# A change to a kernel

A Trainium2 kernel in raw Bass. Each change is traced through the code before it is run; then its result is given, and at the end why.

## The inputs

From the reference program:

~~~python
D_MODEL = 1024
BATCH = 1
SEQ = 256
DEPTH = 1
SSM_HEADS = 16
SSM_HEAD_DIM = 64
SSM_WIDTH = SSM_HEADS * SSM_HEAD_DIM
SSM_GROUPS = 2
SSM_STATE = 128
CONV_WIDTH = 4
CHUNK = 128
CONV_DIM = SSM_WIDTH + 2 * SSM_GROUPS * SSM_STATE
ATT_HEADS = 16
ATT_HEAD_DIM = 64
ATT_WIDTH = ATT_HEADS * ATT_HEAD_DIM
Q_BLOCK = 128
MIX_WIDTH = SSM_WIDTH + ATT_WIDTH
D_FF = 4 * D_MODEL
SPLITS = [SSM_WIDTH,
          SSM_WIDTH + CONV_DIM,
          SSM_WIDTH + CONV_DIM + SSM_HEADS,
          SSM_WIDTH + CONV_DIM + SSM_HEADS + ATT_WIDTH,
          SSM_WIDTH + CONV_DIM + SSM_HEADS + 2 * ATT_WIDTH,
          SSM_WIDTH + CONV_DIM + SSM_HEADS + 3 * ATT_WIDTH]
IN_COLS = SPLITS[-1] + ATT_HEADS
DEEPNORM_ALPHA = (2.0 * DEPTH) ** 0.25
DEEPNORM_BETA = (8.0 * DEPTH) ** -0.25
LN_EPS = 1e-5
RMS_EPS = 1e-5
DEPTH_2 = 2
N_MIXERS = 4
N_MEM = 256
EPS = 1e-6
NEG = -1e30
D_FF_2 = ((8 * D_MODEL // 3 + 255) // 256) * 256
POOL_WINDOWS = (2, 4, 8, 16)
NSA_HEADS = 16
def setup_inputs(seed=0):
    out = dict(first_inputs(seed))
    for name, value in second_inputs(seed + 1).items():
        if name != "x":
            out[name + "_2"] = value
    return out
def setup_inputs(seed=0):
    import zlib
    import numpy as np
    out = dict(_drawn_inputs(seed))
    spreads = {}
    factors = {'b_ada': 3.237,
     'conv_b': 8.0,
     'ssm_norm_w': 3.103,
     'attn_norm_w': 3.121,
     'ln1_b': 5.349,
     'ln2_b': 5.633,
     'ffn1_norm_2': 5.324,
     'mix_norm_2': 3.997,
     'xattn_norm_2': 8.0,
     'mem_norm_2': 8.0,
     'ffn2_norm_2': 6.377,
     'pool_b_2': 3.204,
     'nsa_cmp_pos_2': 2.68,
     'final_norm_2': 2.804}
    for name, (base, spread) in spreads.items():
        noise = np.random.default_rng([zlib.crc32(name.encode()), seed]).standard_normal(out[name].shape)
        drawn = base * np.exp(spread * noise) if base else spread * noise
        out[name] = __import__('jax').numpy.asarray(drawn.astype(out[name].dtype))
    for name, factor in factors.items():
        out[name] = (out[name] * factor).astype(out[name].dtype)
    return out
~~~

## The kernel

This version passes the check below. Parts that the changes do not touch are left out, as marked.

~~~python
from contextlib import ExitStack
import concourse.bass as bass
from concourse import mybir
F32 = mybir.dt.float32
F32R = mybir.dt.float32r
ACT = mybir.ActivationFunctionType
ALU = mybir.AluOpType
AX = mybir.AxisListType
P = 128
S = 256
D = 1024
KC = D // P
# ... lines 13 to 29 left out
_WIDTHS = [("b_ada", 48), ("conv_w", 48), ("conv_b", 12), ("ssm_w", 8), ("attn_w", 8),
           ("ln1_g", 8), ("ln1_b", 8), ("ln2_g", 8), ("ln2_b", 8), ("ffn1", 16), ("mix", 16),
           ("xattn", 16), ("mem", 16), ("ffn2", 16), ("pool_b", 8), ("pool_s", 8), ("final", 8),
# ... lines 33 to 49 left out
_FAMILIES = {
    "att": ([("fox", 32), ("xa0", 8), ("ns", 32), ("nw", 32), ("xa1", 8)],
            {k: None for k in ("qk", "l", "p", "tp", "pt", "pv")} | {"o": 4}),
    "res": ([("wout", 1), ("ln1", 1), ("ffout", 1), ("ln2", 1), ("f1out0", 1), ("pool", 1), ("xo0", 1),
             ("f2out0", 1), ("f1out1", 1), ("no", 1), ("xo1", 1), ("f2out1", 1)],
            {"hi": 8, "lo": 8, "sq": 8, "acc": 8, "mean": 1, "root": 1}),
    "ffn": ([("ffin", 16), ("f1in0", 22), ("f2in0", 22), ("f1in1", 22), ("f2in1", 22)],
            {k: None for k in ("sg", "h", "hi", "lo")}),
    "mix": ([("ssmt", 1), ("foxt", 1), ("xa0t", 1), ("nsat", 1), ("xa1t", 1)],
            {"y": 1, "tr": 4, "tev": 4, "hi": 8, "lo": 8}),
}
_ODD = {("wout", "hi"): 0, ("wout", "lo"): 0, ("wout", "sq"): 0,
        ("ln1", "sq"): 0, ("ln1", "acc"): 0, ("ln1", "mean"): 0, ("ln1", "root"): 0,
        ("ffout", "hi"): 0, ("ffout", "lo"): 0, ("ffout", "sq"): 0, ("ffin", "sg"): 0,
        ("f1out0", "hi"): 0, ("f1out0", "lo"): 0, ("f2out1", "hi"): 0, ("f2out1", "lo"): 0,
# ... lines 65 to 74 left out
        self.name, self.slots, self.size, self.n0, self.j0 = name, slots, size, n0, j0
# ... lines 76 to 85 left out
def build(nc, w, xT_d, memT_d, par_d, rows_d, cond_d, out_d):
# ... lines 87 to 90 left out
    with ctx:
        def sb(name, shape, dt=F32, stack=ctx):
            return stack.enter_context(nc.sbuf_tensor(name, shape, dt))
        def sem(name):
            return ctx.enter_context(nc.semaphore(name))
# ... lines 96 to 102 left out
        memN = sb("memN", [P, KC, S])
        par = sb("par", [P, NPAR])
        rows = sb("rows", [P, 64])
# ... lines 106 to 117 left out
        R = sb("R", [P, S])
# ... lines 119 to 132 left out
        tok = {n: sb("tok_" + n, [P, 2, 32]) for n in ("v", "mag", "e", "den", "y", "y2", "poly", "sp")}
# ... lines 134 to 156 left out
        cond = place("cond", [P, D], F32, 8)
# ... lines 158 to 161 left out
        T8 = place("T8", [P, KC, S], F32, 64)
# ... lines 163 to 170 left out
        mh = place("mh", [P, KC, S], F32R, 48)
        ml = place("ml", [P, KC, S], F32R, 56)
# ... lines 173 to 180 left out
        kT = place("kT", [P, KC, S], F32, 24)
        V = place("V", [P, 2, D], F32, 48)
        ks = place("ks", [P, 2, G_KV, S], F32, 24)
        kw = place("kw", [P, 2, G_KV, S], F32, 32)
        kz = [place(f"kz{b}", [P, KC, S], F32, (24, 56)[b]) for b in range(2)]
        vs = place("vs", [P, 2, 256], F32, 48)
        vw = place("vw", [P, 2, 256], F32, 50)
        Z = place("Z", [P, G_KV, S], F32, 52)
        bk = place("bk", [P, CMP_J, G_KV, NCMP], F32, 56)
        bk_hi = [place(f"bk_hi{b}", [P, CMP_J, 60], F32R, 60 + 8 * b) for b in range(2)]
        bk_lo = [place(f"bk_lo{b}", [P, CMP_J, 60], F32R, 64 + 8 * b) for b in range(2)]
        Xk = place("Xk", [P, KC, S], F32, 40)
        Xv = place("Xv", [P, 2, D], F32, 8)
        LC = place("LC", [P, 2, H * NCMP], F32, 52)
        HX = place("HX", [P, 2, HB], F32, 54)
        VB = place("VB", [P, 512], F32, 56)
        GH = [place(f"GH{b}", [GB, 256], F32, 58 + b) for b in range(2)]
        wa = place("wa", [P, KC, S], F32, 16)
        wb = place("wb", [P, KC, S], F32, 24)
        arena = sb("arena", [P, 80 * 256])
        def pb(name):
            return ctx.enter_context(nc.psum_tensor(name, [P, 512], F32))
        G = [pb(f"G{b}") for b in range(2)]
        L = [pb(f"L{b}") for b in range(2)]
        T = [pb(f"T{b}") for b in range(2)]
        O = [pb(f"O{b}") for b in range(2)]
        sems = {}
        def q(name):
            key = SHARED[name][0] if name in SHARED else name.replace(".", "_")
            if key not in sems:
                sems[key] = sem(key)
            return sems[key]
        def nth(name, count):
            return (SHARED[name][1] if name in SHARED else 0) + count
        s_load = [sem(f"s_load{b}") for b in range(RING)]
        s_hi = sem("s_hi")
        s_lo = sem("s_lo")
        s_mm = sem("s_mm")
# ... lines 219 to 224 stand in the diff
        def mod_buffer(k):
            if k < MOD_FIRST:
                return mod_w[k % 4], (k % 4, 16 * (k // 4 + 1))
            k -= MOD_FIRST
            return mod_w2[k % 2], (4 + k % 2, 16 * (k // 2 + 1))
        beside_slots = {"fox": [("wouta", 0), ("wouta", 1), ("wouta", 2)],
                        "ns": [("xk1", 2), ("xk1", 3), ("xv1", 0)], "nw": [("xv1", 1), ("xv1", 2)]}
        def mem_out(name, slot):
            return Xk[:, 2 * slot:2 * slot + 2, :] if name == "xk1" else Xv[:, :, slot * 256:(slot + 1) * 256]
        def window_sums(own, eng, c0, c1, turns):
            src = T8
            for g, dst in enumerate(turns):
                w_, c = 1 << g, slice(max(c0, 2 * g), c1)
                own(eng.tensor_copy(dst[:, c, 0:w_], src[:, c, 0:w_]))
                own(eng.tensor_tensor(dst[:, c, w_:S], src[:, c, w_:S], src[:, c, 0:S - w_], ALU.add))
                src = dst
        def window_means(own, eng, g):
            dst, c = (wa, wb)[g % 2], slice(2 * g, 2 * g + 2)
            own(eng.tensor_tensor(dst[:, c, 0:16], dst[:, c, 0:16], bc(icnt[:, g, :].unsqueeze(1), [P, 2, 16]), ALU.mult))
            own(eng.tensor_scalar(dst[:, c, 16:S], dst[:, c, 16:S], 1.0 / (2 << g), None, ALU.mult))
            own(eng.tensor_tensor(dst[:, c, :], dst[:, c, :], T8[:, c, :], ALU.subtract))
        def xbc_slot(slot):
            return (slot + 4) % 6
        def pc(name, k=0):
            return par[:, COL[name] + k:COL[name] + k + 1]
        def bc(ap, shape):
            return ap.broadcast_to(shape)
        class Chain:
            def __init__(self, eng, name):
                self.eng, self.sem, self.n = eng, q(name), 0
            def __call__(self, ins):
                self.n += 1
                ins.then_inc(self.sem, 1)
                self.eng.wait_ge(self.sem, self.n)
        def taken(eng, j, i=0, groups=4):
            eng.wait_ge(s_ev[j % 2], j // 2 + 1 + i * (groups // 2))
        def all_taken(eng, j):
            for back in (1, 2):
                taken(eng, j - back)
        def tiles2(bank):
            return bank[:, :].rearrange("p (f c) -> p f c", f=2)
        def h8(ap):
            return ap.rearrange("p (h d) -> p h d", h=8)
        block = ctx.enter_context(nc.Block())
        @block.sync
# ... lines 270 to 277 stand in the diff
                    sp.wait_ge(s_mm, n - RING + 1 + i * RING)
                sp.dma_start(raw[n % RING][:, 0:s.size], w[s.name][slot + i * RING]).then_inc(s_load[n % RING], 16)
            for s in st.values():
                turns = s.slots // RING
                if s.name == "dtf":
                    all_taken(sp, st["xv0"].j0)
                    sp.dma_start(mem_kv[0], kT[:]).then_inc(s_spill, 16)
                if s.name == "xo0":
                    sp.wait_ge(s_mm, st["f1out0"].n0 + 16)
                    sp.wait_ge(s_spill, 32)
                    sp.dma_start(Xk[:], mem_kv[0]).then_inc(s_back, 16)
                    sp.dma_start(Xv[:], mem_kv[1]).then_inc(s_back, 16)
                if turns >= 2:
                    with sp.Fori(0, turns) as i:
                        for slot in range(RING):
# ... lines 293 to 298 stand in the diff
                        all_taken(sp, st["dtf"].j0)
                        sp.dma_start(mem_kv[1], V0[:]).then_inc(s_spill, 16)
            for ft in range(KC):
                sp.wait_ge(q("final"), ft + 1)
                sp.dma_start(out_d[:, ft, :], T8[:, ft, :]).then_inc(s_out, 16)
            sp.wait_ge(s_out, 16 * KC)
        @block.tensor
        def _(pe):
            mm = nc.tensor.matmul
            def mm3(out, l_hi, l_lo, r_hi, r_lo, start, stop):
                mm(out, l_hi, r_hi, start=start, stop=False)
                mm(out, l_hi, r_lo, start=False, stop=False)
                return mm(out, l_lo, r_hi, start=False, stop=stop)
            def slot_begins(s, slot, j, i, groups):
                pe.wait_ge(s_lo, s.n0 + slot + 1 + i * RING)
                if j is not None and j >= 2:
                    pe.wait_ge(s_ev[j % 2], j // 2 + i * (groups // 2))
            def gemm_a(s, slot, j, x_h, x_l, kn=KC, nf=2, k0=0, start=True, stop=True, cols=S,
                       ready=None, i=0, groups=4):
                n = s.n0 + slot
                slot_begins(s, slot, j if start else None, i, groups)
                wh = w_hi[n % RING][:, 0:kn * nf * P].rearrange("p (k f c) -> p k f c", k=kn, f=nf)
                wl = w_lo[n % RING][:, 0:kn * nf * P].rearrange("p (k f c) -> p k f c", k=kn, f=nf)
                for f in range(nf):
                    for k in range(kn):
                        if ready and f == 0:
                            pe.wait_ge(q(ready), nth(ready, k + 1))
                        last = mm3(G[j % 2][:, f * S:f * S + cols], wh[:, k, f, :], wl[:, k, f, :],
                                   x_h[:, k0 + k, 0:cols], x_l[:, k0 + k, 0:cols],
                                   start and k == 0, stop and k == kn - 1)
                last.then_inc(s_mm, 1)
            def gemm_b(s, slot, j, x_h, x_l, width=256, ready=None, k0=0):
                n = s.n0 + slot
                slot_begins(s, slot, j, 0, 4)
                wh = w_hi[n % RING][:, 0:KC * width].rearrange("p (k c) -> p k c", k=KC)
                wl = w_lo[n % RING][:, 0:KC * width].rearrange("p (k c) -> p k c", k=KC)
                for t in range(2):
                    for k in range(KC):
# ... lines 337 to 374 left out
            def mean8(name, bank, ready=None):
                for k in range(KC):
                    if ready:
                        pe.wait_ge(q(ready), k + 1)
                    last = mm(bank[:, 0:S], ones_d[:], T8[:, k, :], start=k == 0, stop=k == KC - 1)
# ... lines 380 to 429 left out
            pe.wait_ge(q("mem.acc"), 1)
            mm(L[1][:, 0:S], ones_d[:], T8[:, 0, :], start=True, stop=True).then_inc(q("mem.var"), 1)
            for slot in range(4):
                gemm_a(st["xk0"], slot, st["xk0"].j0 + slot, mh, ml, ready="mem0.lo" if slot == 0 else None)
            for slot in range(4):
                gemm_b(st["xv0"], slot, st["xv0"].j0 + slot, mh, ml)
            gemm_b(st["dtf"], 0, st["dtf"].j0, x_hi, x_lo, width=32, ready="h0.lo")
# ... lines 437 to 518 left out
            attention("fox", H, HD, lambda t: P * (t + 1), qk_fox, lambda h, c: V[:, c, h * HD:(h + 1) * HD],
                      lambda step: share("fox", step, hid_hi, hid_lo, ready="ssmt.lo"))
# ... lines 521 to 523 left out
            for slot in range(4):
                gemm_a(s, slot, s.j0 + slot, hid_hi, hid_lo, k0=8, ready="foxt.lo" if slot == 0 else None)
# ... lines 526 to 552 left out
            ffn_in(st["ffin"], "ln1.lo")
            ffn_out(st["ffout"], "ffin.lo", HID1, 2)
            mean("ffout", L[0])
            mean8("ffout", L[1], "ffout.sq8")
            def ffn(l, f, before):
                ffn_in(st[f"f{f}in{l}"], before + ".lo", lambda: mean(before, L[0]))
                ffn_out(st[f"f{f}out{l}"], f"f{f}in{l}.lo", HID2, 1)
            def xattn(l, before):
                name = f"xa{l}"
                j = {x: st[f"x{x}{l}"].j0 for x in "qo"}
                for slot in range(4):
                    gemm_a(st[f"xq{l}"], slot, j["q"] + slot, x_hi, x_lo,
                           ready=before + ".lo" if slot == 0 else None)
# ... lines 566 to 577 left out
                for slot in range(4):
                    gemm_a(st[f"xo{l}"], slot, j["o"] + slot, hid_hi, hid_lo,
                           ready=name + "t.lo" if slot == 0 else None)
# ... lines 581 to 584 left out
            for g in range(4):
                j = s.j0 + g
                pe.wait_ge(s_ev[j % 2], j // 2)
                pe.wait_ge(q("pmix.lo"), g + 1)
# ... lines 589 to 598 left out
            for slot in range(4):
                gemm_a(st["nq"], slot, st["nq"].j0 + slot, x_hi, x_lo,
                       ready="f1out1.lo" if slot == 0 else None)
# ... lines 602 to 619 left out
            gemm_a(st["xk1"], 0, st["xk1"].j0, x_hi, x_lo, ready="mem1.lo")
# ... lines 621 to 673 left out
            for slot in range(4):
                gemm_a(st["no"], slot, st["no"].j0 + slot, hid_hi, hid_lo,
                       ready="nsat.lo" if slot == 0 else None)
# ... lines 677 to 680 left out
        def _(act):
# ... lines 682 to 688 left out
            def splits_to(k):
                while at[0] <= min(k, len(split_order) - 1):
                    split(*split_order[at[0]])
                    at[0] += 1
# ... lines 693 to 708 left out
            def features_hi(name, chunk0, gain=None):
                for b in range(4):
                    act.wait_ge(q(name + ".tr"), nth(name + ".tr", b + 1))
                    for f in range(2):
                        ft = 2 * b + f
                        act_(hid_hi[:, chunk0 + ft, :], T[b % 2][:, f * S:(f + 1) * S], ACT.Copy,
                             scale=pc(gain, ft) if gain else 1.0).then_inc(q(name + ".hi"), 1)
# ... lines 716 to 746 left out
            def hi_and_squares(name, ft, gain, squares=True):
                if gain:
                    act_(x_hi[:, ft, :], X[:, ft, :], ACT.Copy, scale=pc(*gain(ft))).then_inc(q(name + ".hi"), 1)
                if squares:
                    act_(T8[:, ft, :], X[:, ft, :], ACT.Square).then_inc(q(name + ".sq"), 1)
            def residual(name, s, gain, nf, per):
                for g in range(KC // nf):
                    if s.name != "pool":
                        splits_to(s.n0 + g * per + per - 1 + AHEAD)
                    taken(act, s.j0 + g)
                    for f in range(nf):
                        hi_and_squares(name, g * nf + f, gain)
            def ffn_in(s, before, width, chunks):
                def slot_(slot, i=0):
                    j = s.j0 + slot
                    if chunks == 2:
                        result(s, slot, i)
                        act_(sg[slot % 2][:, :], G[j % 2][:, :], ACT.Relu).then_inc(s_ev[j % 2], 1)
                    else:
                        taken(act, j, i)
                        act_(sg[slot % 2][:, 0:S], gu[slot % 2][:, 0, :], ACT.Silu).then_inc(q(s.name + ".sg"), 1)
                    act.wait_ge(q(s.name + ".h"), nth(s.name + ".h", slot + 1 + i * RING))
                    c0 = chunks * slot + i * (chunks * RING)
                    act_(hid_hi[:, bass.ds(c0, chunks), :], hb[slot % 2][:, 0:width].rearrange("p (k c) -> p k c", k=chunks),
                         ACT.Copy).then_inc(q(s.name + ".hi"), 1)
                for slot in range(4):
                    splits_to(s.n0 + slot + AHEAD)
                    if slot == 0 and before:
                        root(before, L[0][:, 0:S], eps2)
                    slot_(slot)
                turns = (s.slots - AHEAD) // RING - 1
                with act.Fori(0, turns) as i:
                    for slot in range(4, 8):
                        split(s, slot + AHEAD, i)
                        slot_(slot, i)
                at[0] += turns * RING
                for slot in range(4 + 4 * turns, s.slots):
                    splits_to(s.n0 + slot + AHEAD)
                    slot_(slot)
# ... lines 786 to 798 stand in the diff
                act_(x_hi[:, ft, :], T8[:, ft, :], ACT.Copy).then_inc(q("h0.hi"), 1)
            copies(st["xv0"], lambda k: V0[:, :, k * 256:(k + 1) * 256])
            s = st["xbc"]
            def conv_silu(ft, count):
# ... lines 803 to 808 stand in the diff
                act_(negA[:], rows[:, 32:48], ACT.Exp).then_inc(q("ssm.exp"), 1)
            def z_silu(slot):
                z = st["z"]
                splits_to(z.n0 + slot + AHEAD)
                result(z, slot)
                if slot == 0:
                    act.wait_ge(s_spill, 32)
                act_(Zs[:, :, slot * 256:(slot + 1) * 256], tiles2(G[(z.j0 + slot) % 2]), ACT.Silu)\
                    .then_inc(s_ev[(z.j0 + slot) % 2], 1)
            splits_to(st["dtf"].n0 + AHEAD)
            act.wait_ge(q("ssm.pad"), 1)
            for slot in range(s.slots):
                splits_to(s.n0 + slot + AHEAD)
                result(s, slot)
                f0 = 2 * xbc_slot(slot)
                act_(CX[:, f0:f0 + 2, 3:3 + S], tiles2(G[(s.j0 + slot) % 2]), ACT.Copy)\
                    .then_inc(s_ev[(s.j0 + slot) % 2], 1)
                if slot:
                    f0 = 2 * xbc_slot(slot - 1)
                    conv_silu(f0, 2 * slot - 1)
                    conv_silu(f0 + 1, 2 * slot)
                if slot == 1:
                    exps()
            conv_silu(6, 11)
            conv_silu(7, 12)
            act.wait_ge(q("ssm.bt"), 1)
            act_(BT[:], L[0][:, 0:S].rearrange("p (g c) -> p g c", g=2), ACT.Copy).then_inc(q("ssm.bts"), 1)
            z_silu(0)
            for b in range(4):
                t, fh = divmod(b, 2)
                act.wait_ge(q("ssm.xtr"), b + 1)
                if b == 0:
                    act.wait_ge(s_spill, 16)
                act_(XsT[:, t, fh * 512:(fh + 1) * 512], T[b % 2][:, :], ACT.Copy).then_inc(q("ssm.xt"), 1)
                if b == 1:
                    z_silu(1)
            z_silu(2)
            z_silu(3)
# ... lines 847 to 879 left out
            row_squares("foxt", AO, T8[:, 0:4, :].rearrange("p a b -> p (a b)"))
            features_hi("foxt", 8, "attn_w")
            def layer_norm(name, s, after, nf, per):
# ... lines 883 to 887 left out
                for ft in range(KC):
                    act.wait_ge(q(name + ".cent"), ft + 1)
                    act_(T8[:, ft, :], X[:, ft, :], ACT.Square).then_inc(q(name + ".sq8"), 1)
# ... lines 891 to 894 left out
            def after1(ft):
                if ft == 0:
                    act.wait_ge(q("ln1.mod"), 1)
                act_(T8[:, ft, :], X[:, ft, :], ACT.Identity, bias=ln_mod[:, 1, ft:ft + 1], scale=ln_mod[:, 0, ft:ft + 1])\
                    .then_inc(q("ln1.t"), 1)
                act.wait_ge(q("ln1.t"), ft + 1)
                act_(x_hi[:, ft, :], T8[:, ft, :], ACT.Copy).then_inc(q("ln1.hi"), 1)
            def after2(ft):
                if ft % 2 == 0:
                    own(act_(X[:, ft, :], X[:, ft, :], ACT.Identity, bias=pc("ln2_b", ft), scale=pc("ln2_g", ft)))
# ... lines 905 to 926 left out
            for g in range(4):
                act.wait_ge(q(f"pmix.p{g}"), 1)
                src = (wa, wb)[g % 2]
                act_(x_hi[:, 2 * g:2 * g + 2, :], src[:, 2 * g:2 * g + 2, :], ACT.Copy).then_inc(q("pmix.hi"), 1)
# ... lines 931 to 974 left out
            for ft in range(KC):
                act_(x_hi[:, ft, :], memN[:, ft, :], ACT.Copy, scale=pc("mem", 8 + ft)).then_inc(q("mem1.hi"), 1)
# ... lines 977 to 1021 left out
        def _(dve):
# ... lines 1023 to 1025 left out
            def modulation_half(k, f):
# ... lines 1027 to 1030 left out
                last = v.tensor_tensor_reduce(out=part, in0=part, in1=cond[:], scale=1.0, scalar=0.0, op0=ALU.mult,
# ... lines 1032 to 1053 left out
            def split(s, slot, i=0):
                b = (s.n0 + slot) % RING
                dve.wait_ge(s_hi, s.n0 + slot + 1 + i * RING)
                v.tensor_tensor(w_lo[b][:, 0:s.size], raw[b][:, 0:s.size], w_hi[b][:, 0:s.size].bitcast(F32),
                                ALU.subtract).then_inc(s_lo, 1)
            def splits_to(k):
                while at[0] <= min(k, len(split_order) - 1):
                    split(*split_order[at[0]])
                    at[0] += 1
# ... lines 1063 to 1067 left out
            def inverse(name):
                dve.wait_ge(q(name + ".root"), nth(name + ".root", 1))
                own(v.reciprocal(R[:], Rs[:]))
# ... lines 1071 to 1076 left out
            def features_lo(name, chunk0, gain=None):
                for b in range(4):
                    dve.wait_ge(q(name + ".hi"), nth(name + ".hi", 2 * b + 2))
                    for f in range(2):
                        ft = 2 * b + f
                        v.scalar_tensor_tensor(hid_lo[:, chunk0 + ft, :], T[b % 2][:, f * S:(f + 1) * S],
                                               pc(gain, ft) if gain else 1.0, hid_hi[:, chunk0 + ft, :].bitcast(F32),
                                               ALU.mult, ALU.subtract).then_inc(q(name + ".lo"), 1)
                    dve.wait_ge(q(name + ".lo"), nth(name + ".lo", 2 * b + 2))
                    dve.nop().then_inc(q(name + ".tev"), 1)
            def beside(attention_name, step):
                turn, part = divmod(step, SHARE)
                slots = beside_slots[attention_name]
                if turn < len(slots) and part >= 4:
# ... lines 1091 to 1096 left out
                    last = v.tensor_tensor(w_lo[n % RING][:, c], raw[n % RING][:, c], w_hi[n % RING][:, c].bitcast(F32),
                                           ALU.subtract)
# ... lines 1099 to 1143 left out
            def residual(name, s, nf, per, factor, gain):
                def lo(ft):
                    dve.wait_ge(q(name + ".hi"), nth(name + ".hi", ft + 1))
                    v.scalar_tensor_tensor(x_lo[:, ft, :], X[:, ft, :], pc(*gain(ft)), x_hi[:, ft, :].bitcast(F32),
                                           ALU.mult, ALU.subtract).then_inc(q(name + ".lo"), 1)
                for g in range(KC // nf):
# ... lines 1150 to 1164 left out
                    if gain and g:
                        for f in range(nf):
                            lo((g - 1) * nf + f)
                if gain:
                    for f in range(nf):
                        lo(KC - nf + f)
            def ffn_in(s, before, width, chunks):
                def lo(slot, i=0):
                    dve.wait_ge(q(s.name + ".hi"), nth(s.name + ".hi", slot + 1 + i * RING))
                    c0 = chunks * slot + i * (chunks * RING)
                    v.tensor_tensor(hid_lo[:, bass.ds(c0, chunks), :],
                                    hb[slot % 2][:, 0:width].rearrange("p (k c) -> p k c", k=chunks),
                                    hid_hi[:, bass.ds(c0, chunks), :].bitcast(F32), ALU.subtract)\
                        .then_inc(q(s.name + ".lo"), 1)
                def slot_(slot, split_ahead, i=0):
                    j = s.j0 + slot
                    if chunks == 1:
                        result(s, slot, i)
                        v.tensor_tensor(gu[slot % 2][:], tiles2(G[j % 2]), bc(R[:].unsqueeze(1), [P, 2, S]), ALU.mult)\
                            .then_inc(s_ev[j % 2], 1)
                        split_ahead()
                    if slot:
                        lo(slot - 1, i)
                    if chunks == 1:
                        dve.wait_ge(q(s.name + ".sg"), nth(s.name + ".sg", slot + 1 + i * RING))
                        taken(dve, j, i)
                        other = gu[slot % 2][:, 1, :]
                    else:
                        taken(dve, j, i)
                        other = sg[slot % 2][:, 0:width]
                    v.tensor_tensor(hb[slot % 2][:, 0:width], sg[slot % 2][:, 0:width], other, ALU.mult)\
                        .then_inc(q(s.name + ".h"), 1)
                    if chunks == 2:
                        split_ahead()
                for slot in range(4):
                    if slot == 0 and before:
                        inverse(before)
                    slot_(slot, lambda: splits_to(s.n0 + slot + AHEAD))
                turns = (s.slots - AHEAD) // RING - 1
                with dve.Fori(0, turns) as i:
                    for slot in range(4, 8):
                        slot_(slot, lambda: split(s, slot + AHEAD, i), i)
                at[0] += turns * RING
                for slot in range(4 + 4 * turns, s.slots):
                    slot_(slot, lambda: splits_to(s.n0 + slot + AHEAD))
                lo(s.slots - 1)
            dve.wait_ge(q("consts"), 1)
            own(v.reciprocal(icnt[:], icnt[:]))
            dve.wait_ge(q("mem.sq"), 1)
# ... lines 1214 to 1230 stand in the diff
            own(v.tensor_tensor(memN[:], memN[:], bc(R[:].unsqueeze(1), [P, KC, S]), ALU.mult))
            own(v.tensor_tensor(pool_bs[:], par[:, COL["pool_b"]:COL["pool_b"] + 8],
                                par[:, COL["pool_s"]:COL["pool_s"] + 8], ALU.mult))
            for slot in range(4):
                modulations_to(2 * slot + 2)
                splits_to(slot + AHEAD)
            biased(0, 16)
            dve.wait_ge(s_in, 16)
            for ft in range(KC + 1):
                if ft < KC:
                    v.tensor_scalar(T8[:, ft, :], X[:, ft, :], mod1[:, 8 + ft:9 + ft], mod[:, ft:ft + 1],
                                    ALU.mult, ALU.add).then_inc(q("h0.t"), 1)
                if ft:
                    dve.wait_ge(q("h0.hi"), ft)
                    v.tensor_tensor(x_lo[:, ft - 1, :], T8[:, ft - 1, :], x_hi[:, ft - 1, :].bitcast(F32),
                                    ALU.subtract).then_inc(q("h0.lo"), 1)
            splits_over(st["xv0"])
            s = st["dtf"]
# ... lines 1249 to 1254 stand in the diff
            v.tensor_scalar(tok["v"][:, :, 16:32], tok["v"][:, :, 16:32], -1.0, None, ALU.mult).then_inc(q("ssm.v"), 1)
            def steps_and_gates():
                dve.wait_ge(q("ssm.exp"), 2)
                own(v.tensor_scalar(tok["den"][:], tok["e"][:], 2.0, None, ALU.add))
                own(v.reciprocal(tok["y"][:], tok["den"][:]))
                own(v.tensor_tensor(tok["y"][:], tok["y"][:], tok["e"][:], ALU.mult))
                own(v.tensor_tensor(tok["y2"][:], tok["y"][:], tok["y"][:], ALU.mult))
                own(v.tensor_scalar(tok["poly"][:], tok["y2"][:], 2.0 / 17, 2.0 / 15, ALU.mult, ALU.add))
                for k in (13, 11, 9, 7, 5, 3, 1):
                    own(v.tensor_tensor(tok["poly"][:], tok["poly"][:], tok["y2"][:], ALU.mult))
                    own(v.tensor_scalar(tok["poly"][:], tok["poly"][:], 2.0 / k, None, ALU.add))
                own(v.tensor_tensor(tok["poly"][:], tok["poly"][:], tok["y"][:], ALU.mult))
                own(v.scalar_tensor_tensor(tok["sp"][:], tok["v"][:], 0.0, tok["poly"][:], ALU.max, ALU.add))
                own(v.tensor_copy(dt_t[:], tok["sp"][:, :, 0:16]))
                own(v.tensor_scalar(lf[:], tok["sp"][:, :, 16:32], -1.0, None, ALU.mult))
                own(v.tensor_scalar(negA[:], negA[:], -1.0, None, ALU.mult))
                v.tensor_tensor(a_t[:], dt_t[:], bc(negA[:].unsqueeze(1), [P, 2, H]), ALU.mult).then_inc(q("ssm.a"), 1)
            s = st["xbc"]
            for slot in range(s.slots):
                splits_to(s.n0 + slot + AHEAD)
                taken(dve, s.j0 + slot)
                for ft in (2 * xbc_slot(slot), 2 * xbc_slot(slot) + 1):
                    own(v.tensor_scalar(XB[:, ft, :], CX[:, ft, 3:3 + S], pc("conv_w", 36 + ft), pc("conv_b", ft),
                                        ALU.mult, ALU.add))
                    for k in (2, 1, 0):
                        last = v.scalar_tensor_tensor(XB[:, ft, :], CX[:, ft, k:k + S], pc("conv_w", 12 * k + ft),
                                                      XB[:, ft, :], ALU.mult, ALU.add)
                        if k:
                            own(last)
                    last.then_inc(q("ssm.cv"), 1)
                if slot == 1:
                    steps_and_gates()
            heads8 = lambda ap: bc(ap.unsqueeze(2), [P, 8, HD])
            dve.wait_ge(q("ssm.cb"), 1)
            v.tensor_tensor(CB[:], O[0][:, :].rearrange("p (k c) -> p k c", k=4), bc(U[:].unsqueeze(1), [P, 4, P]),
                            ALU.mult).then_inc(q("ssm.cbm"), 1)
            for b in range(4):
                t, fh = divmod(b, 2)
# ... lines 1293 to 1300 left out
            for u in range(9):
# ... lines 1302 to 1305 left out
                if u and u % 2 == 0:
# ... lines 1307 to 1312 left out
                    if c == 1:
                        dve.wait_ge(q("ssm.off"), g + 1)
                        tmp = T8[:, 0:2, :].rearrange("p a b -> p (a b)")
# ... lines 1316 to 1346 left out
            def layer_norm(name, s, gate0, nf, per):
# ... lines 1348 to 1353 left out
                for ft in range(KC):
                    v.tensor_tensor(X[:, ft, :], X[:, ft, :], L[0][:, 0:S], ALU.subtract).then_inc(q(name + ".cent"), 1)
                dve.wait_ge(q(name + ".cent"), KC)
                inverse(name)
            def normalised(name, ft):
                v.tensor_tensor(X[:, ft, :], X[:, ft, :], R[:], ALU.mult).then_inc(q(name + ".xn"), 1)
# ... lines 1360 to 1366 left out
            for ft in range(KC):
                dve.wait_ge(q("ln1.hi"), nth("ln1.hi", ft + 1))
                v.tensor_tensor(x_lo[:, ft, :], T8[:, ft, :], x_hi[:, ft, :].bitcast(F32), ALU.subtract)\
                    .then_inc(q("ln1.lo"), 1)
            for ft in range(KC):
                last = v.tensor_scalar(X[:, ft, :], X[:, ft, :], pc("ln1_g", ft), pc("ln1_b", ft), ALU.mult, ALU.add)
# ... lines 1373 to 1378 left out
            for ft in range(0, KC, 2):
                dve.wait_ge(q("ffout.xn"), ft + 2)
                v.tensor_scalar(X[:, ft + 1, :], X[:, ft + 1, :], pc("ln2_g", ft + 1), pc("ln2_b", ft + 1),
                                ALU.mult, ALU.add).then_inc(q("ln2.odd"), 1)
            for ft in range(KC):
                dve.wait_ge(q("ln2.hi"), nth("ln2.hi", ft + 1))
                v.scalar_tensor_tensor(x_lo[:, ft, :], X[:, ft, :], pc("ffn1", ft), x_hi[:, ft, :].bitcast(F32),
                                       ALU.mult, ALU.subtract).then_inc(q("ln2.lo"), 1)
            def scaled_queries(s, scale, before):
                for slot in range(4):
# ... lines 1389 to 1393 left out
                    v.scalar_tensor_tensor(qT[:, 2 * slot:2 * slot + 2, :], tiles2(G[j % 2]), scale,
                                           bc(R[:].unsqueeze(1), [P, 2, S]), ALU.mult, ALU.mult).then_inc(s_ev[j % 2], 1)
# ... lines 1396 to 1407 left out
            for ft in range(KC):
                v.scalar_tensor_tensor(T8[:, ft, :], X[:, ft, :], pc("mix", ft), R[:], ALU.mult, ALU.mult)\
# ... lines 1410 to 1416 left out
            for g, src in enumerate((wa, wb, wa, wb)):
                c = slice(2 * g, 2 * g + 2)
                dve.wait_ge(q("pmix.hi"), g + 1)
                v.tensor_tensor(x_lo[:, c, :], src[:, c, :], x_hi[:, c, :].bitcast(F32), ALU.subtract)\
                    .then_inc(q("pmix.lo"), 1)
            dve.wait_ge(q("pmix.x"), KC)
            residual("pool", st["pool"], 2, 0, lambda ft: pc("pool_s", ft), lambda ft: ("xattn", ft))
# ... lines 1424 to 1431 left out
            def scaled_keys(s, turn):
# ... lines 1433 to 1435 left out
                v.tensor_tensor(gu[turn % 2][:], tiles2(G[s.j0 % 2]), bc(R[:].unsqueeze(1), [P, 2, S]), ALU.mult)\
                    .then_inc(s_ev[s.j0 % 2], 1)
            for b, name in enumerate(("nkc", "nvc")):
# ... lines 1439 to 1450 left out
                v.tensor_tensor(bk_lo[b][:], bk[:].rearrange("p j g n -> p j (g n)"), bk_hi[b][:].bitcast(F32),
                                ALU.subtract).then_inc(q("nsa.bk"), 1)
# ... lines 1453 to 1457 left out
            for ft in range(KC):
                dve.wait_ge(q("mem1.hi"), ft + 1)
                v.scalar_tensor_tensor(x_lo[:, ft, :], memN[:, ft, :], pc("mem", 8 + ft), x_hi[:, ft, :].bitcast(F32),
                                       ALU.mult, ALU.subtract).then_inc(q("mem1.lo"), 1)
# ... lines 1462 to 1480 left out
            for t in range(2):
# ... lines 1482 to 1485 left out
                v.tensor_tensor(heads(LC[:, t, :]), heads(LC[:, t, :]), each(wc[:, t, :]), ALU.subtract)\
# ... lines 1487 to 1515 left out
            for ft in range(KC):
                v.scalar_tensor_tensor(T8[:, ft, :], X[:, ft, :], pc("final", ft), R[:], ALU.mult, ALU.mult)\
                    .then_inc(q("final"), 1)
        @block.gpsimd
        def _(pool):
# ... lines 1521 to 1534 left out
            def load_modulation(k):
                w_, load = mod_buffer(k)
                if MOD_FIRST > k >= 4:
                    pool.wait_ge(q("ada"), k - 3)
                if k >= MOD_FIRST + 2:
                    pool.wait_ge(q("ada"), k - 1)
                g_.dma_start(w_[:], w["ada"][k]).then_inc(q(f"ada_load{load[0]}"), 16)
            for t_, x_ in ((ones_d, 1.0 / D), (ones, 1.0), (zero, 0.0), (eps1, EPS1), (eps2, EPS2), (ident, 0.0),
                           (U, 1.0), (SG, 1.0), (mask, 0.0), (vis, 1.0), (own_rows, 1.0), (cmask, 0.0), (KD, 0.0)):
                last = g_.memset(t_[:], x_)
            own(last)
            select(ident[:], [[-1, P]], 1, ALU.not_equal, 1.0)
            select(U[:], [[1, P]], -1, ALU.is_ge, 0.0)
            select(SG[:, P:2 * P], [[-1, P]], 1, ALU.is_gt, 0.0)
            select(mask[:, P:2 * P], [[-1, P]], 1, ALU.is_ge, NEG)
            select(vis[:], [[0, 1]], 1, ALU.is_ge, 0.0, base=-31)
            for t in range(2):
                select(cmask[:, t, :], [[-16, NCMP]], 1, ALU.is_ge, NEG, base=P * t - 31)
            select(own_rows[:], [[-NCMP, 8]], 1, ALU.is_ge, 0.0)
            select(own_rows[:], [[NCMP, 8]], -1, ALU.is_ge, 0.0, base=NCMP - 1)
            own(g_.iota(icnt[:, 3, :], [[1, 16]], base=1, channel_multiplier=0, allow_small_or_imprecise_dtypes=True))
            for g in range(4):
                last = g_.tensor_scalar(icnt[:, g, :], icnt[:, 3, :], float(2 << g), None, ALU.min)
            own(last)
            g_.nop().then_inc(q("consts"), 1)
            for k in range(MOD_FIRST):
                pool.wait_ge(s_load[min(k, 2) + 1], 16)
                load_modulation(k)
            pool.wait_ge(q("ada"), MOD_FIRST)
            own(g_.memset(CX[:, :, 0:3], 0.0))
            g_.nop().then_inc(q("ssm.pad"), 1)
            pool.wait_ge(q("ssm.a"), 1)
            for u in range(8):
                c, g, hq = u // 4, u // 2 % 2, u % 2
                if u >= 2:
                    pool.wait_ge(q("ssm.seg"), u - 1)
                g_.tensor_tensor(AS[u % 2][:], bc(SG[:, P:2 * P].unsqueeze(1), [P, 4, P]),
                                 bc(a_t[:, c, 8 * g + 4 * hq:8 * g + 4 * hq + 4].unsqueeze(2), [P, 4, P]), ALU.mult)\
# ... lines 1573 to 1578 stand in the diff
                                                bc(rows[:, 48:64].unsqueeze(2), [P, H, HD]), ALU.mult)
                    last.then_inc(q("ssm.dx"), 1)
            def scaled_masks(h):
                g_.tensor_scalar(RB[h % 2][:, 0:P], SG[:, P:2 * P], lf[:, 0, h:h + 1], None, ALU.mult)
                g_.tensor_scalar(RB[h % 2][:, P:3 * P], SG[:, :], lf[:, 1, h:h + 1], None, ALU.mult)\
                    .then_inc(q("fox.rb"), 1)
            pool.wait_ge(q("ssmt.in"), 1)
            for k in range(MOD_FIRST, 20):
                if k == MOD_FIRST + 2:
                    zeros("fox", kz[0], kz[1])
                if k == 18:
                    scaled_masks(0)
                    scaled_masks(1)
                load_modulation(k)
            for h in range(2, H):
                if h in (4, 6, 8, 11):
                    load_modulation({4: 20, 6: 21, 8: 22, 11: 23}[h])
                pool.wait_ge(q("fox.qk"), nth("fox.qk", 2 * h - 2))
                scaled_masks(h)
            def sums(name, src, event, count=lambda k: k + 1):
                for ft in range(KC):
                    event(ft)
                    if ft == 0:
                        ins = g_.tensor_copy(acc[:], src[:, 0, :])
                    else:
                        pool.wait_ge(q(name + ".acc"), nth(name + ".acc", ft))
                        ins = g_.tensor_tensor(acc[:], acc[:], src[:, ft, :], ALU.add)
                    ins.then_inc(q(name + ".acc"), 1)
            def squares(name):
                sums(name, T8, lambda ft: pool.wait_ge(q(name + ".sq"), nth(name + ".sq", ft + 1)))
            sums("wout", X, lambda ft: taken(pool, st["woutb"].j0 + ft // 2))
            sums("ffout", X, lambda ft: taken(pool, st["ffout"].j0 + ft))
            squares("ln2")
            squares("f1out0")
            pool.wait_ge(q("f1out0.acc"), nth("f1out0.acc", KC))
            pool.wait_ge(q("pmix.h"), 4)
            window_sums(own, g_, 0, 4, (wa, wb))
            for g in range(2):
# ... lines 1617 to 1660 left out
def lay_out(x):
# ... lines 1662 to 1694 left out
    parts = {"b_ada": _cols(g("b_ada")),
# ... lines 1696 to 1699 left out
             "xattn": _cols(g("xattn_norm_2")), "mem": _cols(g("mem_norm_2")), "ffn2": _cols(g("ffn2_norm_2")),
# ... lines 1701 to 1705 left out
    rows = np.concatenate([g("dt_bias")[0], g("f_bias")[0], g("a_log")[0], g("d_skip")[0]])
    rows = np.ascontiguousarray(np.broadcast_to(rows, (P, 64)))
    cond = np.ascontiguousarray(np.broadcast_to(g("c"), (P, D)))
    return out, _features(g("x")[0]), _features(g("mem_2")[0]), par, rows, cond
def kernel(**inputs):
# ... lines 1711 to 1713 left out
    streams, x, mem, par, rows, cond = lay_out(inputs)
# ... lines 1715 to 1720 left out
    args = [given(n, a) for n, a in (("xT", x), ("memT", mem), ("par_in", par), ("rows_in", rows),
                                 ("cond_in", cond))]
# ... lines 1723 to 1726 left out
~~~

## The check

Each version is built for the chip and then run in the instruction-level simulator with its race detector on. The run must end, and the outputs must be finite and agree with the reference within bounds. A version can fail by a data race, a semaphore race, a deadlock, NaN or inf, wrong values, a read of memory that it has not written, or a refusal by the build. The simulator fills memory that was never written with NaN and refuses most reads of bytes that still belong to an earlier tile. The race detector takes semaphore waits and drains, with what follows from them, as order. Queue order serves between TensorE's matmuls and transposes, except in the row-tile case below; on another engine it does not order a compute instruction's write after an earlier compute instruction's read, whatever the distance. It also counts as data races, when nothing orders them, two engines on one PSUM bank and 32-partition quadrant, reads included; two matmuls from different row tiles of one tiling mode into one bank and quadrant; and two Pool instructions in which different Q7 cores both read or both write the same 16 partitions, the cores being counted from each operand's start partition. A wait on an engine's compute instruction covers its earlier compute instructions. Most reads of SBUF or PSUM bytes last written under another tensor's name are refused, padding included.

## Change 1, to the kernel above

~~~diff
--- before.py
+++ after.py
@@ -219,6 +219,7 @@
         s_ev = [sem(f"s_ev{b}") for b in range(2)]
         s_in = sem("s_in")
         s_par = sem("s_par")
+        s_rows = sem("s_rows")
         s_spill = sem("s_spill")
         s_back = sem("s_back")
         s_out = sem("s_out")
@@ -270,8 +271,6 @@
         def _(sp):
             sp.dma_start(memN[:], memT_d).then_inc(q("mem_in"), 16)
             sp.dma_start(par[:], par_d).then_inc(s_par, 16)
-            sp.dma_start(rows[:], rows_d).then_inc(s_par, 16)
-            sp.dma_start(cond[:], cond_d).then_inc(q("cond_in"), 16)
             def load(s, slot, i=0):
                 n = s.n0 + slot
                 if n >= RING:
@@ -293,6 +292,9 @@
                             load(s, slot, i)
                 for slot in range(turns * RING if turns >= 2 else 0, s.slots):
                     load(s, slot)
+                    if s.n0 + slot == 1:
+                        sp.dma_start(rows[:], rows_d).then_inc(s_rows, 16)
+                        sp.dma_start(cond[:], cond_d).then_inc(q("cond_in"), 16)
                     if s.n0 + slot == 3:
                         sp.dma_start(X[:], xT_d).then_inc(s_in, 16)
                     if s.name == "xbc" and slot == 4:
@@ -786,13 +788,15 @@
             act.wait_ge(q("mem_in"), 16)
             act_(T8[:], memN[:], ACT.Square).then_inc(q("mem.sq"), 1)
             act.wait_ge(q("consts"), 1)
-            act.wait_ge(s_par, 32)
             root("mem", L[1][:, 0:S], eps2, ".var")
-            act.wait_ge(q("cond_in"), 16)
-            act_(cond[:], cond[:], ACT.Silu).then_inc(q("cact"), 1)
+            splits_to(0)
+            act.wait_ge(s_par, 16)
             for ft in range(KC):
                 act.wait_ge(q("mem0.t"), ft + 1)
                 act_(mh[:, ft, :], T8[:, ft, :], ACT.Copy).then_inc(q("mem0.hi"), 1)
+            splits_to(1)
+            act.wait_ge(q("cond_in"), 16)
+            act_(cond[:], cond[:], ACT.Silu).then_inc(q("cact"), 1)
             copies(st["xk0"], lambda k: kT[:, 2 * k:2 * k + 2, :])
             for ft in range(KC):
                 act.wait_ge(q("h0.t"), ft + 1)
@@ -803,6 +807,7 @@
                 act.wait_ge(q("ssm.cv"), count)
                 act_(XB[:, ft, :], XB[:, ft, :], ACT.Silu).then_inc(q("ssm.conv"), 1)
             def exps():
+                act.wait_ge(s_rows, 16)
                 act.wait_ge(q("ssm.v"), 1)
                 own(act_(tok["mag"][:], tok["v"][:], ACT.Abs))
                 act_(tok["e"][:], tok["mag"][:], ACT.Exp, scale=-1.0).then_inc(q("ssm.exp"), 1)
@@ -1214,17 +1219,17 @@
             for half in (4, 2):
                 own(v.tensor_tensor(T8[:, 0:half, :], T8[:, 0:half, :], T8[:, half:2 * half, :], ALU.add))
             v.tensor_tensor(T8[:, 0, :], T8[:, 0, :], T8[:, 1, :], ALU.add).then_inc(q("mem.acc"), 1)
-            dve.wait_ge(s_par, 32)
+            dve.wait_ge(s_par, 16)
             dve.wait_ge(q("mem.root"), 1)
             own(v.reciprocal(R[:], Rs[:]))
-            for ft in range(KC + 1):
-                if ft < KC:
-                    v.scalar_tensor_tensor(T8[:, ft, :], memN[:, ft, :], pc("mem", ft), R[:], ALU.mult, ALU.mult)\
-                        .then_inc(q("mem0.t"), 1)
-                if ft:
-                    dve.wait_ge(q("mem0.hi"), ft)
-                    v.tensor_tensor(ml[:, ft - 1, :], T8[:, ft - 1, :], mh[:, ft - 1, :].bitcast(F32),
-                                    ALU.subtract).then_inc(q("mem0.lo"), 1)
+            for ft in range(KC):
+                v.scalar_tensor_tensor(T8[:, ft, :], memN[:, ft, :], pc("mem", ft), R[:], ALU.mult, ALU.mult)\
+                    .then_inc(q("mem0.t"), 1)
+            splits_to(0)
+            for ft in range(KC):
+                dve.wait_ge(q("mem0.hi"), ft + 1)
+                v.tensor_tensor(ml[:, ft, :], T8[:, ft, :], mh[:, ft, :].bitcast(F32), ALU.subtract)\
+                    .then_inc(q("mem0.lo"), 1)
             splits_to(1)
             dve.wait_ge(q("cact"), 1)
             dve.wait_ge(q("mem0.t"), KC)
@@ -1249,6 +1254,7 @@
             splits_to(s.n0 + AHEAD)
             result(s, 0)
             t32 = lambda c0: bc(rows[:, c0:c0 + 32].unsqueeze(1), [P, 2, 32])
+            dve.wait_ge(s_rows, 16)
             v.tensor_tensor(tok["v"][:], G[s.j0 % 2][:, 0:64].rearrange("p (t c) -> p t c", t=2), t32(0), ALU.add)\
                 .then_inc(s_ev[s.j0 % 2], 1)
             taken(dve, s.j0)
@@ -1573,6 +1579,7 @@
                     .then_inc(q("ssm.as"), 1)
                 if u == 1:
                     pool.wait_ge(q("ssm.xt"), 4)
+                    pool.wait_ge(s_rows, 16)
                     for t in range(2):
                         last = g_.tensor_tensor(Y[:, t, :].rearrange("p (h d) -> p h d", h=H),
                                                 XsT[:, t, :].rearrange("p (h d) -> p h d", h=H),
~~~

### Trace

1. The diff in order.
   - A new semaphore `s_rows` is created.
   - SP no longer issues `rows` and `cond` at the start, so `s_par` ends at 16 instead of 32.
   - SP issues them after the load with `s.n0 + slot == 1`: `rows` adds 16 to `s_rows`, `cond` adds 16 to `cond_in`.
   - ACT start: the `s_par` wait moves behind `root` and becomes 16; `splits_to(0)` comes before the `mh` copies, `splits_to(1)` and the `cond` Silu after them.
   - ACT `exps` waits `s_rows`.
   - DVE start: `s_par` 16; the fused `T8`/`ml` loop becomes two loops with `splits_to(0)` between them.
   - DVE waits `s_rows` before `tok["v"]`.
   - Pool waits `s_rows` at `u == 1` before `Y`.

2. `s_rows`. One DMA increments it by 16 and three engines wait for 16; nothing else in the printed lines touches it. The Trainium skill says that only the full 16 means all data has landed, and that two DMAs in flight on one semaphore can fill each other's count. Each of `s_par` and `s_rows` now has exactly one DMA, so neither threshold can be met by a different transfer. One more of the 256 semaphores on the core, of which some are reserved, is taken; the names shared through `SHARED` keep the total down, but the full count is not printable from the visible lines.

3. SP issue point. For a four-slot first stream `turns = 4 // RING`; with the `s_load` indices and `s.n0 + slot == 3` used in the same branch, the first stream takes the plain loop. Trips: `load` 0, `load` 1, then `rows` and `cond`, then `load` 2, `load` 3, then `X`. `if n >= RING` is false for these, so SP waits on nothing before `cond`. Global slot 1 belongs to one stream only, so each DMA is issued once. Could a branch skip it? `X` is issued by the same construction at 3 in the same loop, and slot 1 precedes slot 3 in that stream, provided that both lie in the four-slot `xk0`, which `for slot in range(4)` on PE supports. Closed.

4. Readers of `rows`. Columns 0:32 are read by `t32(0)` in the `tok["v"]` add, directly behind the new DVE wait. Columns 32:48 are read by `act_(negA[:], rows[:, 32:48], ACT.Exp)` inside `exps`, which now begins with `act.wait_ge(s_rows, 16)`. Columns 48:64 are read on Pool in the `Y` multiply, behind `pool.wait_ge(s_rows, 16)`. The layout `dt_bias`, `f_bias`, `a_log`, `d_skip` with 16 heads each makes exactly these 64 columns. All four parts are covered.

5. Readers of `cond`. ACT waits `cond_in` 16, applies Silu in place, and increments `cact`. The DVE modulation reads `in1=cond[:]`, and the retained `dve.wait_ge(q("cact"), 1)` stands before `modulations_to`. The later DMA issue moves only the arrival; the tensor is still written under its own name before ACT reads it. `cond` covers units 8 to 11 of `work_space`; in the arena behind it `mh` is 48 to 55, `ml` 56 to 63, `T8` 64 to 71, so the starting work printed here does not touch its bytes. The modulation buffers' places stand in left-out lines, but they were live beside `cond` already.

6. Readers of `par`. DVE's first is `pc("mem", ft)`, behind `s_par` 16. ACT's later gains follow its own wait for 16. With a single DMA on `s_par`, 16 is complete. A remaining wait for 32 would hang; the printed text has only the two, both lowered, and left-out lines show none.

7. Could ACT and DVE wait on each other? ACT: `root` needs `mem.var`, which PE posts after DVE's `mem.acc`; then `splits_to(0)` waits for the slot 0 load and raises `s_hi` to 1. DVE: after `mem.root` and the reciprocal it posts `mem0.t` 1 to 8 without waiting on ACT, then `splits_to(0)` waits `s_hi` 1, already ahead of ACT's `mem0.t` waits. ACT then takes `mem0.t` 1 and posts `mem0.hi` 1; the middle trip takes 4 and posts 4; the last takes 8 and posts 8. DVE takes `mem0.hi` 1, 4, 8 and posts `mem0.lo` alike. ACT `splits_to(1)` raises `s_hi` to 2; DVE `splits_to(1)` waits for 2. ACT waits `cond_in` and posts `cact`; DVE waits for it. Each wait points at an instruction that does not depend on the waiter. No cycle.

8. The separated DVE loop and same-engine order. The `ml` subtraction reads `T8[:, ft]`, written by DVE. The Trainium skill warns that DVE's drain does not make a read after a write safe without a semaphore. `mem0.hi` at `ft + 1` comes from an ACT copy that itself waited `mem0.t` at `ft + 1`, so the write is ordered for ft 0 and ft 7 alike. `mh[:, ft]` is ordered by the same wait.

9. Writes after reads around it. The first `T8` writes overwrite slice 0, which PE read for `mem.var`; `mem.root` follows that matmul. Slices 1 to 7 were read by the DVE additions: the last addition posts `mem.acc`, which PE waits for before `mem.var`, and the `mem.root` wait carries that back. The in-place `memN` multiply follows `mem0.t` at KC, which covers the reads of `memN` and `R`. Later `h0.t` writes overwrite `T8`: ACT's reads are covered by `mem0.hi` 8, and DVE's last `ml` read by the `own` on the `memN` multiply, since a wait on a later DVE instruction covers it. Closed.

10. Earlier splits. `at[0]` on each engine goes from 0 to 1 to 2, so later `splits_to` calls continue from slot 2 and none repeats. ACT writes `w_hi[0]` and `w_hi[1]` and DVE `w_lo[0]` and `w_lo[1]`, first uses of the ring. `load` 4 into `raw[0]` waits `s_mm` 1, which follows PE's wait `s_lo` 1, so it follows both reads of `raw[0]`. PE's slot 0 still needs `s_lo` 1 and `mem0.lo` 1 to 8, both of which DVE posts before it waits for `cact`.

11. Forecast. No printed access loses its order. The riskiest new access is the separated `T8` read for `ml`, closed by `dve.wait_ge(q("mem0.hi"), ft + 1)` through ACT's `mem0.t` wait; next is the delayed `rows`, closed by the three `s_rows` waits. The residue is an unseen wait or reader, or the semaphore total. The version should pass.

Verdict before the run: it passes the check (chance of passing: 90 in 100).

### Result

The version passed the check.

## Why change 1 passed

A near version failed with a semaphore race:

~~~text
SemaphoreRace: DVE (I-12334) waits for semaphore $110 s_par >= 16, which can be met by SP (I-53) (incremented it to 16) and also by SP (I-56) (incremented it to 32): on hardware the wait may pass after either.
~~~

From that version to this one:

~~~diff
--- before.py
+++ after.py
@@ -220,4 +220,5 @@
         s_in = sem("s_in")
         s_par = sem("s_par")
+        s_rows = sem("s_rows")
         s_spill = sem("s_spill")
         s_back = sem("s_back")
@@ -293,5 +294,5 @@
                     load(s, slot)
                     if s.n0 + slot == 1:
-                        sp.dma_start(rows[:], rows_d).then_inc(s_par, 16)
+                        sp.dma_start(rows[:], rows_d).then_inc(s_rows, 16)
                         sp.dma_start(cond[:], cond_d).then_inc(q("cond_in"), 16)
                     if s.n0 + slot == 3:
@@ -790,4 +791,5 @@
             root("mem", L[1][:, 0:S], eps2, ".var")
             splits_to(0)
+            act.wait_ge(s_par, 16)
             for ft in range(KC):
                 act.wait_ge(q("mem0.t"), ft + 1)
@@ -806,4 +808,5 @@
                 act_(XB[:, ft, :], XB[:, ft, :], ACT.Silu).then_inc(q("ssm.conv"), 1)
             def exps():
+                act.wait_ge(s_rows, 16)
                 act.wait_ge(q("ssm.v"), 1)
                 own(act_(tok["mag"][:], tok["v"][:], ACT.Abs))
@@ -1252,4 +1255,5 @@
             result(s, 0)
             t32 = lambda c0: bc(rows[:, c0:c0 + 32].unsqueeze(1), [P, 2, 32])
+            dve.wait_ge(s_rows, 16)
             v.tensor_tensor(tok["v"][:], G[s.j0 % 2][:, 0:64].rearrange("p (t c) -> p t c", t=2), t32(0), ALU.add)\
                 .then_inc(s_ev[s.j0 % 2], 1)
@@ -1576,4 +1580,5 @@
                 if u == 1:
                     pool.wait_ge(q("ssm.xt"), 4)
+                    pool.wait_ge(s_rows, 16)
                     for t in range(2):
                         last = g_.tensor_tensor(Y[:, t, :].rearrange("p (h d) -> p h d", h=H),
~~~

The weak spot is moving `rows` away from `par` while the wait for `par` drops from 32 to 16. That wait protects the first read of `pc("mem", ft)` on DVE, so 16 must mean that `par` has landed.

It does mean that, because `sp.dma_start(rows[:], rows_d).then_inc(s_rows, 16)` leaves `par` as the only printed transfer on `s_par`. The near version wrote `.then_inc(s_par, 16)` there. Its message has DVE wait for `s_par >= 16`, met by SP I-53, which reached 16, and by I-56, which reached 32: the `par` and `rows` transfers, the only two that raise `s_par` in the SP block, which is printed whole. The message gives the fault: on hardware the wait may pass after either transfer, so a count of 16 does not say which of the two has landed. The DMA skill page gives the hardware reason: two transfers in flight on one semaphore can fill each other's count, and only the full 16 means that all data has landed.

The original kernel kept both transfers on `s_par`, but its waits were for 32, the sum of both.

Now `s_rows` at 16 stands before the printed reads of `rows`: in `exps`, before `t32(0)` is used, and before Pool's `Y` multiply. ACT's `act.wait_ge(s_par, 16)` covers its later gains. The earlier splits add no cycle: DVE posts all `mem0.t` counts before it waits for `s_hi`.

The trace in hindsight. The forecast was right. Step 2 decided it: `s_par` and `s_rows` carry one DMA each, so a threshold of 16 cannot be met by another transfer, which is the fault of the near version. Steps 4 and 6 completed it with the readers of `rows` and the two lowered waits. Step 3's stream order and ring length, step 5's modulation buffers, step 6's search for a wait of 32 and step 2's semaphore total rested partly on left-out lines. The pass settles these for the simulator and the build: no remaining wait hung, no data race was reported, and the semaphores fitted. No chip run is shown.

To carry over. When one of two DMA transfers that share a semaphore is moved later and the wait is lowered to the first one's count, check that each transfer then has its own semaphore, or that the later one's increment is ordered after that wait or after the first one's increments, and that each reader waits for the one carrying its data.
